# A change to a kernel

A Trainium2 kernel in raw Bass. Each change is traced through the code before it is run; then its result is given, and at the end why.

## The inputs

From the reference program:

~~~python
D_MODEL = 1024
BATCH = 1
SEQ = 256
DEPTH = 2
GRID_W = 64
CTX_LEN = 256
EPS = 1e-6
NEG_INF = -1e30
D_A = 1024
K_A = 3
N_HEADS = 8
N_KV = 2
HEAD_DIM = 128
GROUP = N_HEADS // N_KV
Q_W = N_HEADS * HEAD_DIM
KV_W = N_KV * HEAD_DIM
WINDOW = 128
BLOCK = 128
ROPE_THETA = 10000.0
D_C = 1024
K_C = 4
LRU_BLOCKS = 8
LRU_BS = D_C // LRU_BLOCKS
LRU_C = 8.0
D_D = 1024
K_D = 31
N_BRANCH = 4
D_FF = -(-8 * D_MODEL // (3 * 256)) * 256
SPLIT_SIZES = (D_A, D_A, D_A, Q_W, KV_W, KV_W, D_C, D_C, D_D, D_D, N_BRANCH * D_MODEL)
N_IN = 3 * D_A + Q_W + 2 * KV_W + 2 * D_C + 2 * D_D + N_BRANCH * D_MODEL
kernel_name = 'hybrid_parallel_dit_block'
_drawn_inputs = setup_inputs
def setup_inputs(seed: int = 0) -> dict:
    key = jax.random.key(seed)
    ks = iter(jax.random.split(key, 40))
    f32 = jnp.float32
    def nrm(shape, scale):
        return jax.random.normal(next(ks), shape, f32) * scale
    u = jax.random.uniform(next(ks), (DEPTH, 2, D_C), f32, 0.9, 0.999)
    s = u ** (1.0 / LRU_C)
    lam = jnp.log(s) - jnp.log1p(-s)
    return {
        'x': nrm((BATCH, SEQ, D_MODEL), 1.0),
        'c': nrm((BATCH, D_MODEL), 1.0),
        'ctx': nrm((BATCH, CTX_LEN, D_MODEL), 1.0),
        'c_ctx': nrm((D_MODEL,), 1.0),
        'w_mod': nrm((DEPTH, D_MODEL, 6 * D_MODEL), 0.5 * D_MODEL ** -0.5),
        'b_mod': nrm((DEPTH, 6 * D_MODEL), 0.02),
        'g_mix': 1.0 + nrm((DEPTH, D_MODEL), 0.02),
        'w_in': nrm((DEPTH, D_MODEL, N_IN), D_MODEL ** -0.5),
        'conv_a': nrm((DEPTH, K_A, D_A), K_A ** -0.5),
        'sink': nrm((DEPTH, N_HEADS), 0.5),
        'conv_c': nrm((DEPTH, K_C, D_C), K_C ** -0.5),
        'conv_c_b': nrm((DEPTH, D_C), 0.02),
        'lru_wa': nrm((DEPTH, 2, LRU_BLOCKS, LRU_BS, LRU_BS), LRU_BS ** -0.5),
        'lru_ba': nrm((DEPTH, 2, D_C), 0.02),
        'lru_wx': nrm((DEPTH, 2, LRU_BLOCKS, LRU_BS, LRU_BS), LRU_BS ** -0.5),
        'lru_bx': nrm((DEPTH, 2, D_C), 0.02),
        'lru_lam': lam,
        'conv_d': nrm((DEPTH, K_D, D_D), K_D ** -0.5),
        'conv_d_b': nrm((DEPTH, D_D), 0.02),
        'ln_d_g': 1.0 + nrm((DEPTH, D_D), 0.02),
        'ln_d_b': nrm((DEPTH, D_D), 0.02),
        'w_a_out': nrm((DEPTH, D_A, D_MODEL), D_A ** -0.5),
        'w_b_out': nrm((DEPTH, Q_W, D_MODEL), Q_W ** -0.5),
        'w_c_out': nrm((DEPTH, D_C, D_MODEL), D_C ** -0.5),
        'w_d_out': nrm((DEPTH, D_D, D_MODEL), D_D ** -0.5),
        'w_out': nrm((DEPTH, D_MODEL, D_MODEL), D_MODEL ** -0.5),
        'g_ffn': 1.0 + nrm((DEPTH, D_MODEL), 0.02),
        'w_ffn_in': nrm((DEPTH, D_MODEL, 2 * D_FF), D_MODEL ** -0.5),
        'w_ffn_out': nrm((DEPTH, D_FF, D_MODEL), D_FF ** -0.5),
        'g_final': 1.0 + nrm((D_MODEL,), 0.02),
    }
def setup_inputs(seed=0):
    import zlib
    import numpy as np
    out = dict(_drawn_inputs(seed))
    spreads = {}
    factors = {'g_mix': 3.714,
     'sink': 8.0,
     'lru_ba': 48.656,
     'lru_bx': 37.798,
     'conv_d_b': 38.489,
     'ln_d_g': 64.0,
     'ln_d_b': 64.0,
     'g_ffn': 7.502,
     'g_final': 8.419,
     'conv_c_b': 3.563}
    for name, (base, spread) in spreads.items():
        noise = np.random.default_rng([zlib.crc32(name.encode()), seed]).standard_normal(out[name].shape)
        drawn = base * np.exp(spread * noise) if base else spread * noise
        out[name] = jnp.asarray(drawn.astype(out[name].dtype))
    for name, factor in factors.items():
        out[name] = (out[name] * factor).astype(out[name].dtype)
    return out
~~~

## The kernel

This version passes the check below. Parts that the changes do not touch are left out, as marked.

~~~python
from contextlib import ExitStack
import numpy as np
import concourse.bass as bass
from concourse import mybir
P = 128
F32 = mybir.dt.float32
F32R = mybir.dt.float32r
ALU = mybir.AluOpType
ACT = mybir.ActivationFunctionType
AX = mybir.AxisListType
ds = bass.ds
DEPTH = 2
D = 1024
KC = D // P
NX = 256
NC = 256
NT = NX + NC
HEADS, KVH, HD = 8, 2, 128
# ... lines 19 to 28 left out
HALF = SLAB // 2
SHORT = FF_PARTS[-1] * P
LAST_OUT = f"ff_out{len(FF_PARTS) - 1}"
# ... lines 32 to 35 left out
UNIT_AT = {at: w for w, at in enumerate((name, i) for name, lo, hi in UNIT_RUN for i in range(lo, hi))}
# ... lines 37 to 68 left out
STAGES = [("c_in", 8), ("kv", 2), ("q", 4), ("d_in", 8), ("c_out", 8), ("b_out", 8), ("a_cu", 8), ("a_b", 4),
# ... lines 70 to 72 left out
LAYER_SLABS = sum(n for _, n in STAGES)
# ... lines 74 to 81 left out
def unit_column(w, c):
    at = 0
    for lo, hi in UNIT_BATCHES:
        both = [x for x in range(lo, hi) if unit_vectors(x) == 2]
        if lo <= w < hi:
            return at + 16 * (w - lo if c == 0 else hi - lo + w - lo)
        at += 16 * (hi - lo + len(both))
# ... lines 89 to 92 left out
def pair_base(layer, stage):
    n = layer * LAYER_SLABS
    for name, k in STAGES:
        if name == stage:
            return n // 2
# ... lines 98 to 104 stand in the diff
        self.names = names.split()
        self.base = base
    def at(self, n, name):
        return n * len(self.names) + (self.base + self.names.index(name) + 1)
def build(nc, stream, modw, lruw, xT, cT, prm, rope, consts, outT):
    with ExitStack() as ctx:
# ... lines 111 to 122 left out
        S, SR = sb_and_rounded("S", KC * NT)
        G = sb("G", KC * GW)
        CD = sb("CD", KC * NT)
# ... lines 126 to 129 left out
        TMP, TMPR = sb_and_rounded("TMP", 7 * NT)
# ... lines 131 to 145 left out
        PS = ctx.enter_context(nc.psum_tensor("PS", [P, 8, 512], F32))
# ... lines 147 to 153 left out
        KT = [tmp(0), tmp(1)]
        KH = [SR[:, t * NT:(t + 1) * NT] for t in range(2)]
        KL = [TMPR[:, t * NT:(t + 1) * NT] for t in range(2)]
# ... lines 157 to 163 left out
        QH = [SR[:, (2 + s) * NT:(3 + s) * NT] for s in range(2)]
        QL = [TMPR[:, (2 + s) * NT:(3 + s) * NT] for s in range(2)]
# ... lines 166 to 178 left out
        def row(t, j, w=NT, a=0):
            return t[:, j * NT + a:j * NT + a + w] if isinstance(j, int) else t[:, ds(j * NT + a, w)]
# ... lines 181 to 201 left out
        def bank(b, w=NT, a=0):
            return PS[:, b, a:a + w]
# ... lines 204 to 216 left out
        lo_done = [[sem(f"lo_done{h}_{s}") for s in range(2)] for h in range(2)]
# ... lines 218 to 231 left out
        def stage_sems(l):
            a = {}
            def st(name, names=""):
                a[name] = Steps(sem(f"{name}_{l}"), names)
            def both(name, names, turns):
                a[name] = Steps(sem(name), names) if l == 0 else Steps(L[0][name].sem, names, turns * len(names.split()))
# ... lines 238 to 252 left out
            both("cf_a", "ru sq th", KC)
            both("cf_v", "u0 u1 u2 u3 p", KC)
            both("ci_a", "r0 r1 i0 i1 t0 t1 a0 a1", KC)
            both("ci_s", "s0 s1", KC)
            both("ci_v", "iu0 iu1 w0 w1", KC)
            both("ci_r", "b0 b1 h0 h1 rec y", KC)
            st("ci_h", "zh")
            st("ci_l", "zl")
            st("ci_p", "gates")
            st("ac_a", "c" if l else "c zh")
            st("ac_v", "c0 c1 c2" if l else "c0 c1 c2 zl")
            st("cd")
            both("bz_h", "z", KC)
            both("bz_l", "z", KC)
            both("ab_a", "z0 z1", KC // 2)
            st("ab_v", "p0 l0 l1" if l else "e0 e1 p0 p1 l0")
            for nm in ("co", "ao", "do"):
                both(f"{nm}_a", "sg", KC)
            st("bo_a", "sg")
            both("ao_v", "t", KC)
            both("do_v", "t", KC)
            st("bo_v", "s")
            again("kv_a", "c0 sw v0 v1 x0 x1 h0 h1")
            again("kv_v", "a0 a1 b0 s0 b1 s1 vl l0 l1")
            st("q_a", "sw x0 x1" if l == 0 else "sw")
            st("q_v", "a0 b0 s0 b1 s1")
            ctx_unit = l == 0
# ... lines 280 to 286 stand in the diff
            tiles = range(KC)
            again("ln_v", " ".join([f"a{k}" for k in tiles[1:]] + ["mu"] + [f"c{k}" for k in tiles] + [f"v{k}" for k in tiles[1:]]
                                + ["rstd", "n0"]
# ... lines 290 to 292 left out
            st("ln_h")
            st("ln_l")
            st("pad_v")
            st("ws_a")
            st("ws_v")
            for nm in ("wo", "fo"):
                st(f"{nm}_v", "x0")
            for f in range(len(FF_PARTS)):
                both(f"fi{f}_a", "sg zh", FF_PARTS[f])
                both(f"fi{f}_v", "p z", FF_PARTS[f])
# ... lines 303 to 312 left out
            for s in range(2):
                e.wait_ge(tile_done[s], 2 * pair_base(l, stage))
        def out_of(e, l, stage, n):
# ... lines 316 to 321 stand in the diff
            return 2 if l == 0 else 1
        @block.sync
        def _(sp):
            def load(n, s, words=SLAB):
                sp.dma_start(RAW[:, s * SLAB:s * SLAB + words], slab_of(stream, n)[:, 0:words]).then_inc(raw_loaded[s], 16)
            def load_unit(w):
# ... lines 328 to 330 left out
                elif w == 1:
# ... lines 332 to 348 left out
            for l in range(DEPTH):
# ... lines 350 to 354 left out
                sp.dma_start(CD[:, :], lruw[l]).then_inc(lru_loaded, 16)
# ... lines 356 to 372 left out
                if l == 0:
                    units = {pair_base(0, name) + i - (w == 0): w for (name, i), w in UNIT_AT.items()}
# ... lines 375 to 381 left out
            for j in range(4):
                part = slice(j * KC // 4 * NX, (j + 1) * KC // 4 * NX)
                sp.wait_ge(fin_v, 1 + NX // P + (j + 1) * KC // 4)
                sp.dma_start(outT[:, part], CD[:, part]).then_inc(out_stored, 16)
            sp.wait_ge(out_stored, 64)
        @block.gpsimd
        def _(pool):
# ... lines 389 to 440 left out
        def _(pe):
# ... lines 442 to 449 left out
            def products(s, t, z, w, k, nk=KC):
                zh, zl, at = z
# ... lines 452 to 506 left out
            def stage(l, name, ops, nk=KC, before=None, pairs=None, ready=None):
                b = pair_base(l, name)
                first, end = pairs or (0, dict(STAGES)[name] // 2)
# ... lines 510 to 646 left out
            for l in range(DEPTH):
# ... lines 648 to 654 left out
                def gates(n):
# ... lines 656 to 658 left out
                    for g in range(4):
                        last = mm(bank(4 + g), CD[:, n * NT + g * P:n * NT + (g + 1) * P], tmp(n % 2), True, True)
# ... lines 661 to 667 left out
                b = pair_base(l, "kv")
# ... lines 669 to 680 left out
                        last.then_inc(tile_done[1], 1)
                units = 3 if l == 0 else 2
                dv, da, dp = a["di_v"], a["di_a"], a["di_p"]
# ... lines 684 to 689 stand in the diff
                        mm(bank(4 + u), QH[s][:, block], KL[kv], False, False)
                        last = mm(bank(4 + u), QL[s][:, block], KH[kv], False, True)
                    else:
                        for q in range(2):
                            block, out = slice(NX + q * P, NX + (q + 1) * P), bank(6, NC, q * NC)
                            mm(out, QH[s][:, block], KH[kv][:, NX:NT], True, False)
                            mm(out, QH[s][:, block], KL[kv][:, NX:NT], False, False)
                            last = mm(out, QL[s][:, block], KH[kv][:, NX:NT], False, True)
                    last.then_inc(a["di_s"].sem, 1)
                def turn(n, u):
# ... lines 700 to 702 left out
                    last.then_inc(dp.sem, 1)
                PTHS = TMPR[:, 5 * NT:7 * NT].rearrange("p (u k t) -> p u k t", u=2, k=4)
                PTLS = PADR[:, 0:2 * NT].rearrange("p (u k t) -> p u k t", u=2, k=4)
                def weigh(n, which, kv):
                    first = which == "o01"
                    pe.wait_ge(da.sem, da.at(n, "t1" if first else "t2"))
                    out = bank(7, 2 * P, 0 if first else NX).rearrange("p (u t) -> p u t", u=2)
                    def keys(t, r):
                        return t[:, :, r] if first else t[:, 0].rearrange("p (q r) t -> p q r t", q=2)[:, :, r]
                    chunks = [(r, r if first else 2 + r) for r in range(4 if first else 2)]
                    for r, c in chunks:
                        mm(out, values(4, kv, c), keys(PTHS, r), r == 0, False)
                        mm(out, values(6, kv, c), keys(PTHS, r), False, False)
                    pe.wait_ge(a["di_l"].sem, a["di_l"].at(n, "p1" if first else "p2"))
                    for r, c in chunks:
                        last = mm(out, values(4, kv, c), keys(PTLS, r), False, r == len(chunks) - 1)
                    last.then_inc(dp.sem, 1)
# ... lines 720 to 723 left out
                pe.wait_ge(a["kv_v"].sem, a["kv_v"].at(0, "l1"))
                pe.wait_ge(a["ci_r"].sem, a["ci_r"].at(KC - 1, "h1"))
                for u in range(2):
                    scores(0, u, 0, 0)
# ... lines 728 to 739 stand in the diff
                        for done in range(done, steps):
                            t, k = divmod(done, KC)
                            if done == KC // 2:
                                second_half(b + n // 2, s)
                            last = products(s, t, H, W, k)
# ... lines 745 to 756 stand in the diff
                for s in range(2):
                    slab(b, s, [(H, W), (Z, W)], order=(1, 0) if s and l == 0 else (0, 1), halves=1)
                stage(l, "b_out", [(H, W), (Z2 if l else Z, W)], before=lambda k: pe.wait_ge(a["bz_l"].sem, a["bz_l"].at(k, "z")))
# ... lines 760 to 800 left out
        def _(act):
            def fn(out, in_, f, **kw):
                return nc.scalar.activation(out, in_, f, **kw)
            def high(m, s, halves=range(2), half=HALF):
                act.wait_ge(raw_loaded[s], 16 * m + 16)
                for h in halves:
                    x = slice(s * SLAB + h * half, s * SLAB + (h + 1) * half)
                    fn(WH[:, x], RAW[:, x], ACT.Copy).then_inc(hi_done[s], 1)
# ... lines 809 to 816 left out
            def mod_copy(q, u):
                act.wait_ge(mod_used[1], u + 1)
                fn(MROW[q % 2], bank(5 + q % 2, NX), ACT.Copy).then_inc(mod_copied, 1)
# ... lines 820 to 850 left out
            def stage_and_squares(l, name, after, nm, w):
                b, end = pair_base(l, name), (l, name) == (DEPTH - 1, STAGES[-1][0])
# ... lines 853 to 874 left out
            def unscaled_high(l, rows, shifts=False):
                a, vectors = L[l], range(seqs_of(l))
                if shifts:
                    act.wait_ge(a["mod_v"].sem, a["mod_v"].at(0, "a2" if l else "a3"))
                    for c in vectors:
                        fn(ushift(HH, c), shift_of(c), ACT.Copy).then_inc(a["un_h"].sem, 1)
# ... lines 881 to 938 left out
            for l in range(DEPTH):
# ... lines 940 to 949 left out
                ks = a["kv_a"]
                b = pair_base(l, "c_in")
                fa, fv = a["cf_a"], a["cf_v"]
                def front(n):
                    s, m = n % 2, b + n // 2
                    act.wait_ge(tile_done[s], 2 * m + 1)
                    fn(padded(n, 2), seqs(bank(2 * s), 2), ACT.Copy).then_inc(fa.sem, 1)
# ... lines 957 to 981 left out
                def z_high(n):
                    act.wait_ge(a["ci_r"].sem, a["ci_r"].at(n, "y"))
                    fn(row(ZH, n, W), lru(n, 5, W), ACT.Copy).then_inc(a["ci_h"].sem, 1)
                for n in range(KC):
# ... lines 986 to 989 left out
                    high(m + 1, s)
# ... lines 991 to 995 left out
                def swapped(source, home):
                    for q in range(4):
                        to, at = slice(32 * q, 32 * q + 32), slice(32 * (q ^ 1), 32 * (q ^ 1) + 32)
                        last = fn(PS[to, home, 0:NT].rearrange("p (t n) -> p t n", t=2), source[at, :, 0:NX], ACT.Copy)
                    return last
                b = pair_base(l, "kv")
                tiles(b, 0)
                for t in range(2):
                    fn(KR[t], bank(t), ACT.Copy).then_inc(*((slab_out[0], 1) if t else (ks.sem, 1)))
                act.wait_ge(slab_out[1], b + 1)
                high(b + 1, 0)
# ... lines 1007 to 1009 left out
                act.wait_ge(ks.sem, ks.at(0, "c0"))
                out_of(act, l, "kv", 0)
                swapped(CD[:, 4 * NT:6 * NT].rearrange("p (t n) -> p t n", t=2), 6).then_inc(ks.sem, 1)
                act.wait_ge(a["ci_l"].sem, KC - 1)
                tiles(b, 1)
                for t in range(2):
                    fn(row(SR, 4 + t), bank(2 + t), ACT.Copy).then_inc(ks.sem, 1)
                high(b + 1, 1)
                roots(KC - 1)
# ... lines 1019 to 1024 stand in the diff
                    return body
                def q_in(n, s, m):
                    qs = a["q_a"].sem
                    if n == 0:
# ... lines 1029 to 1034 stand in the diff
                            fn(row(CD, 2 * n + t, NC, NX), bank(2 * s + t, NC, NX), ACT.Copy).then_inc(qs, 1)
                b = pair_base(l, "q")
                act.wait_ge(a["kv_v"].sem, a["kv_v"].at(0, "a1"))
# ... lines 1038 to 1057 stand in the diff
                    sm = 14 * u
                    act.wait_ge(dv.sem, dv.at(n, f"n{u}"))
                    if u < 2:
                        fn(seqs(bank(4 + u), 2) if l and n == 0 else PR[u], seqs(bank(4 + u), 2), ACT.Exp, scale=SCALE, bias=SM[:, sm + 4:sm + 5],
                           accum_out=SM[:, sm + 6:sm + 7]).then_inc(da.sem, 1)
                    else:
                        for q in range(2):
                            fn(PR[0][:, q], bank(6, NC, q * NC), ACT.Exp, scale=SCALE,
                               bias=SM[:, sm + 4 + q:sm + 5 + q], accum_out=SM[:, sm + 6 + q:sm + 7 + q]).then_inc(da.sem, 1)
                    act.wait_ge(dv.sem, dv.at(n, f"f{u}"))
                    q = 2 if u == 2 else 1
                    fn(SM[:, sm + 8:sm + 8 + q], SM[:, sm + 8:sm + 8 + q], ACT.Exp).then_inc(da.sem, 1)
                tiles(b + 1, 1)
                high(b + 2, 1)
                for u in range(2):
                    probs(0, u)
                if l == 0:
                    z_high(KC - 1)
# ... lines 1076 to 1081 stand in the diff
                        if u == 2:
                            act.wait_ge(dp.sem, dp.at(n, "o01"))
                        if (n, u) == (0, 1):
                            act.wait_ge(a["ci_l"].sem, KC)
                        fn(PTH[u % 2], bank(4 + u), ACT.Copy).then_inc(da.sem, 1)
                    for u in range(2):
                        if n > 0:
# ... lines 1089 to 1094 stand in the diff
                    turned(1)
                    if units == 3:
                        turned(2)
# ... lines 1098 to 1106 stand in the diff
                        high(m + 1, s)
                b = pair_base(l, "d_in")
# ... lines 1109 to 1118 stand in the diff
                        high(m + 1, s)
                        all_out(act, l, "c_out")
                        gate("co")(n, s, m)
                        fn(row(ZH, n, W, NX), row(CD, n, W), ACT.Copy).then_inc(a["bz_h"].sem, 1)
                else:
                    stage(l, "c_out", gate("co"), some=(0, 3))
                    b = pair_base(l, "c_out") + 3
                    tiles(b, 0)
# ... lines 1127 to 1133 stand in the diff
                    gate("co")(KC - 1, 1, b)
                    high(b + 1, 1)
                stage(l, "b_out", gate("bo"))
                def a_cu(n, s, m):
                    sa, sv = a["ac_a"], a["ac_v"]
                    fn(tmp(s, 0, W), bank(2 * s, W), ACT.Copy).then_inc(sa.sem, 1)
                    if l:
                        return
                    act.wait_ge(sv.sem, sv.at(n, "c2"))
                    fn(row(ZH, n, W), tmp(2 + s, 0, W), ACT.Copy).then_inc(sa.sem, 1)
                stage(l, "a_cu", a_cu)
                def a_b(n, s, m):
                    for t in range(2):
# ... lines 1147 to 1150 left out
                        fn(row(ZH, 2 * n + t, W), bank(6 + t, W) if l else tmp(2 * s + t, 0, W), ACT.Copy).then_inc(a["ab_a"].sem, 1)
# ... lines 1152 to 1154 left out
                for k in range(KC):
                    act.wait_ge(lv.sem, lv.at(0, f"c{k}"))
                    fn(padded(k, C), seqs(row(CD, k, W), C), ACT.Square).then_inc(la.sem, 1)
# ... lines 1158 to 1166 left out
                for k in range(KC):
                    act.wait_ge(lv.sem, max(lv.at(0, f"n{k}"), lv.at(0, f"s{k - 2}") if k > 1 else 0))
                    fn(bank(5 + k % 2, W), row(CD, k, W), ACT.Sigmoid, bias=par(l, "ln_b", k)).then_inc(la.sem, 1)
# ... lines 1170 to 1188 left out
                for k in range(KC):
                    act.wait_ge(lv.sem, lv.at(0, f"s{k}"))
                    fn(row(ZH, k, W), row(CD, k, W), ACT.Copy).then_inc(a["ln_h"].sem, 1)
# ... lines 1192 to 1196 left out
                for s in range(2):
                    if s:
                        act.wait_ge(tile_done[s], 2 * b + 1)
                        for k in range(KC - 1):
                            out_of(act, l, "d_out", k)
                            fn(row(ZH, k, W), row(S, k, W), ACT.Copy).then_inc(a["ws_a"].sem, 1)
# ... lines 1203 to 1210 left out
                fn(row(ZH, KC - 1, W), row(S, KC - 1, W), ACT.Copy).then_inc(a["ws_a"].sem, 1)
# ... lines 1212 to 1220 left out
                turns = (3, 5) if l else (5, 6)
# ... lines 1222 to 1224 left out
                fn(tmp(1, 0, W), bank(7, W), ACT.Copy).then_inc(a["un_h"].sem, 1)
                if l:
                    table(ACT.Sigmoid)
                for f in range(len(FF_PARTS)):
                    fa, fv = a[f"fi{f}_a"], a[f"fi{f}_v"]
                    def ff_in(n, s, m):
                        fn(tmp(s, 0, W), bank(2 * s, W), ACT.Sigmoid).then_inc(fa.sem, 1)
                        act.wait_ge(fv.sem, fv.at(n, "z"))
                        fn(row(HH, n, W), bank(7, W), ACT.Copy).then_inc(fa.sem, 1)
                    def unscaled_in(m):
# ... lines 1235 to 1241 left out
                        fn(row(HH, 0, W), bank(7, W), ACT.Copy).then_inc(fa.sem, 1)
# ... lines 1243 to 1253 left out
        def _(dve):
            V = nc.vector
            def tt(out, x, y, op):
                return V.tensor_tensor(out, x, y, op)
# ... lines 1258 to 1261 left out
            MUL, ADD, SUB, MAX = ALU.mult, ALU.add, ALU.subtract, ALU.max
            def stage(l, name, body, some=None, opening=None):
# ... lines 1264 to 1285 left out
                else:
                    turn = b + hi == pair_base(l, LAST_OUT)
# ... lines 1288 to 1354 left out
                dve.wait_ge(lv.sem, lv.at(0, "p0"))
# ... lines 1356 to 1376 left out
            for l in range(DEPTH):
# ... lines 1378 to 1398 left out
                if l == 0:
# ... lines 1400 to 1408 left out
                    for p in range(KC // 2):
                        dve.wait_ge(mod_cols, p + 1)
                        for c in range(2):
                            tt(MOD[:, c * 48:c * 48 + 16].rearrange("p (h n) -> p h n", h=2)[:, :, 2 * p:2 * p + 2],
                               PS[:, 4, 0:32].rearrange("p (h n c) -> p c h n", h=2, c=2)[:, c, :, 2 * p:2 * p + 2],
                               par(l, "b_mod", 0, 16).rearrange("p (h n) -> p h n", h=2)[:, :, 2 * p:2 * p + 2], ADD).then_inc(mv.sem, 1)
                        dve.wait_ge(mv.sem, mv.at(0, f"m1_{p}"))
                        for c in range(2):
                            stt(AMP[:, c * KC + 2 * p:c * KC + 2 * p + 2], MOD[:, c * 48 + 8 + 2 * p:c * 48 + 10 + 2 * p], 1.0,
                                par(l, "g_mix", 2 * p, 2), ADD, MUL).then_inc(mv.sem, 1)
# ... lines 1419 to 1422 left out
                        def first_low(k, c):
                            dve.wait_ge(na, KC + 1 + 2 * k + c + 1)
                            stt(row(HL, k, NX, c * NX), row(S, k, NX, c * NX), MOD[:, c * 48 + k:c * 48 + k + 1],
                                row(HH, k, NX, c * NX).bitcast(F32), ADD, SUB).then_inc(nh, 1)
# ... lines 1427 to 1442 left out
                def norm(nm, which, shift, c_all):
# ... lines 1444 to 1453 left out
                    def lows(k):
                        for c in [c for c in range(c_all) if not on_gpsimd(k, c, c_all)]:
                            dve.wait_ge(na, KC + 1 + k * c_all + c + 1)
                            stt(row(rest, k, NX, c * NX), scratch(nm, k, c, c_all),
                                MOD[:, c * 48 + shift + k:c * 48 + shift + k + 1],
                                row(rounded, k, NX, c * NX).bitcast(F32), ADD, SUB).then_inc(nh, 1)
# ... lines 1460 to 1481 left out
                def lows(n):
                    s, m = n % 2, b + n // 2
                    for h in range(2):
                        dve.wait_ge(hi_done[s], 2 * m + (h + 1))
                        x = slice(s * SLAB + h * HALF, s * SLAB + (h + 1) * HALF)
                        tt(WL[:, x], RAW[:, x], WH[:, x].bitcast(F32), SUB).then_inc(lo_done[h][s], 1)
                def front(n):
# ... lines 1489 to 1500 left out
                    stt(padded(n, C), seqs(tmp(4, 0, W), C), 1.0 / GELU_A, seqs(bank(2 * s + 1, W), C), ADD, MUL).then_inc(fv.sem, 1)
                def gelu(n):
                    s = n % 2
                    dve.wait_ge(fa.sem, fa.at(n, "th"))
                    stt(padded(n, C), seqs(tmp(4, 0, W), C), 1.0, seqs(bank(2 * s + 1, W), C), ADD, MUL).then_inc(slab_out[s], 1)
                def weights(n):
                    for d in range(2):
                        dve.wait_ge(aa.sem, aa.at(n, f"i{d}"))
                        u, i = tmp(n % 2), lru(n, 2 * d + 1)
                        stt(seqs(i, 2), seqs(i, 2), 1.0, seqs(u, 2) if d else ctx_first(u), ADD, MUL).then_inc(av.sem, 1)
                def sums(n):
                    for d in range(2):
# ... lines 1513 to 1515 left out
                        stt(x, lru(n, 6 + d), 1.0, x, ADD, MUL).then_inc(av.sem, 1)
                def driven(n, d):
                    return bank(4 + d) if n == KC - 1 else lru(n, 2 * d + 1)
                def drives(n):
                    for d in range(2):
                        dve.wait_ge(a["ci_s"].sem, a["ci_s"].at(n, f"s{d}"))
                        dve.wait_ge(av.sem, av.at(n, f"w{d}"))
                        tt(driven(n, d), lru(n, 2 * d + 1), lru(n, 2 * d), MUL).then_inc(ar.sem, 1)
                def scans(n):
                    for d in range(2):
# ... lines 1526 to 1529 left out
                        V.tensor_tensor_scan(h, c, x, 0.0, MUL, ADD).then_inc(ar.sem, 1)
                def outputs(n):
                    dve.wait_ge(ar.sem, ar.at(n, "h1"))
                    tt(seqs(lru(n, 0, W), C), ctx_first(lru(n, 4))[:, 0:C], seqs(lru(n, 5, W), C), ADD).then_inc(ar.sem, 1)
# ... lines 1534 to 1560 left out
                def gated(which, first=False, at=0):
                    def body(n, s, m):
                        sa = a[which + "_a"]
                        dve.wait_ge(sa.sem, sa.at(n, "sg"))
                        if first:
                            tt(row(S, n, W), tmp(at + s, 0, W), bank(2 * s + 1, W), MUL).then_inc(slab_out[s], 1)
                        else:
                            sv = a[which + "_v"]
                            dve.wait_ge(slab_out[1 - s], m + (1 + s))
                            tt(bank(7, W), tmp(s, 0, W), bank(2 * s + 1, W), MUL).then_inc(sv.sem, 1)
                            dve.wait_ge(sv.sem, sv.at(n, "t"))
                            tt(row(S, n, W), row(S, n, W), bank(7, W), ADD).then_inc(slab_out[s], 1)
                    return body
                def cosines(sa, sv, n, s, out):
# ... lines 1575 to 1587 stand in the diff
                dve.wait_ge(av.sem, av.at(KC - 1, "iu1"))
                for t in range(2):
                    if t == 0:
                        dve.wait_ge(a["kv_a"].sem, a["kv_a"].at(0, "c0"))
                    else:
                        out_of(dve, l, "kv", 0)
                    tt(KT[t][:, 0:NX], KR[t][:, 0:NX], COS, MUL).then_inc(kv.sem, 1)
                turned(kv, ks, 0, 6, lambda t: KT[t][:, 0:NX])
# ... lines 1596 to 1623 stand in the diff
                    q = 2 if u == 2 else 1
                    return (SM[:, 14 * u + 2 * j:14 * u + 2 * j + q] for j in range(7))
                def maxima(n, u):
                    sink = par(l, "sink", n)
# ... lines 1628 to 1630 left out
                    mx, mm_, nm, _, es, _, _ = scalars(u)
                    dve.wait_ge(a["di_s"].sem, a["di_s"].at(n, f"s{u}"))
                    if u < 2:
                        far = bank(4 + u, P, (1 - u) * P)
                        step(tt(far, far, TRI[u], ADD), f"k{u}")
# ... lines 1636 to 1640 left out
                    ts(es, mm_, -1.0, sink, MUL, ADD).then_inc(dv.sem, 1)
                def normalised(n, u):
# ... lines 1643 to 1645 left out
                    _, _, _, dn, es, d2, rd = scalars(u)
                    dve.wait_ge(da.sem, da.at(n, f"e{u}"))
                    step(tt(d2, dn, es, ADD), f"d{u}")
# ... lines 1649 to 1667 left out
                def turned_low(n, u):
                    dve.wait_ge(da.sem, da.at(n, f"t{u}"))
                    tt(PTL[u % 2], bank(4 + u), PTH[u % 2].bitcast(F32), SUB).then_inc(a["di_l"].sem, 1)
                def d_in_slab(n, s, m):
# ... lines 1672 to 1692 left out
                    dve.wait_ge(da.sem, da.at(n, "th"))
                    stt(padded(n, C), padded(n, C), 1.0, seqs(bank(2 * s, W), C), ADD, MUL).then_inc(slab_out[s], 1)
# ... lines 1695 to 1697 left out
                def conv_d(taps):
                    sv = a["cd"].sem
                    for i, k in taps:
                        for t in range(2):
# ... lines 1702 to 1705 left out
                            if k > 0:
                                dve.wait_ge(sv, 2 * conv_order().index((i, k - 1)) + t + 1)
# ... lines 1708 to 1711 left out
                            ins.then_inc(sv, 1)
                all_out(dve, l, "c_out")
                b = pair_base(l, "c_out")
                for n in range(KC):
                    s, m = n % 2, b + n // 2
                    conv_d(conv_taps("c_out", n))
                    if n == KC - 1 and l == 0:
                        for k in range(KC):
                            dve.wait_ge(a["bz_h"].sem, a["bz_h"].at(k, "z"))
                            z_low(k, W, row(CD, k, W)).then_inc(a["bz_l"].sem, 1)
                    dve.wait_ge(tile_done[s], 2 * m + 2)
                    gated("co", first=True)(n, s, m)
                    if l:
                        dve.wait_ge(a["bz_h"].sem, a["bz_h"].at(n, "z"))
                        z_low(n, W, row(CD, n, W), NX).then_inc(a["bz_l"].sem, 1)
# ... lines 1727 to 1729 left out
                for n in range(KC):
# ... lines 1731 to 1737 left out
                    tt(part, tmp(s, 0, W), bank(2 * s + 1, W), MUL).then_inc(slab_out[s], 1)
                    conv_d(taps[-1:])
                    dve.wait_ge(slab_out[s], m + 2)
                    tt(row(S, n, W), row(S, n, W), part, ADD).then_inc(a["bo_v"].sem, 1)
# ... lines 1742 to 1744 left out
                for n in range(KC):
                    s, m = n % 2, b + n // 2
                    sa, sv, taps = a["ac_a"], a["ac_v"], conv_taps("a_cu", n)
# ... lines 1748 to 1750 left out
                    dve.wait_ge(sa.sem, sa.at(n, "c"))
# ... lines 1752 to 1754 left out
                    for k in range(TAPS_A):
                        if k == 0:
                            dve.wait_ge(slab_out[s], m + 2)
                        else:
                            dve.wait_ge(sv.sem, sv.at(n, f"c{k - 1}"))
# ... lines 1760 to 1763 left out
                        (stt(o, src, w, acc, MUL, ADD) if k else ts(o, src, w, None, MUL)).then_inc(sv.sem, 1)
                        conv_d(taps[2 + k:3 + k])
                    conv_d(taps[2 + TAPS_A:])
                    if l == 0:
                        dve.wait_ge(sa.sem, sa.at(n, "zh"))
                        z_low(n, W, tmp(2 + s, 0, W)).then_inc(sv.sem, 1)
                all_out(dve, l, "a_b")
                b = pair_base(l, "a_b")
                for n in range(KC // 2):
                    s, m = n % 2, b + n // 2
                    sa, sv, taps = a["ab_a"], a["ab_v"], conv_taps("a_b", n)
                    conv_d(taps[:3])
                    dve.wait_ge(tile_done[s], 2 * m + 2)
                    if l:
                        dve.wait_ge(a["ac_v"].sem, a["ac_v"].at(2 * n + 1, "c2"))
                        if n > 0:
                            dve.wait_ge(sv.sem, sv.at(n - 1, "l1"))
                        for t in range(2):
                            tt(bank(6 + t, W), bank(2 * s + t, W), row(S, 2 * n + t, W, NX), MUL)\
                                .then_inc(*((slab_out[s], 1) if t else (sv.sem, 1)))
                    else:
                        dve.wait_ge(a["ac_v"].sem, a["ac_v"].at(2 * n + 1, "zl"))
                        for t in range(2):
                            tt(tmp(2 * s + t, 0, W), row(ZH, 2 * n + t, W).bitcast(F32), row(ZL, 2 * n + t, W).bitcast(F32), ADD)\
                                .then_inc(sv.sem, 1)
                        for t in range(2):
                            dve.wait_ge(sv.sem, sv.at(n, f"e{t}"))
                            tt(tmp(2 * s + t, 0, W), bank(2 * s + t, W), tmp(2 * s + t, 0, W), MUL).then_inc(sv.sem, 1)
                    conv_d(taps[3:5])
                    for t in range(2):
                        dve.wait_ge(sa.sem, sa.at(n, f"z{t}"))
                        z_low(2 * n + t, W, bank(6 + t, W) if l else tmp(2 * s + t, 0, W))\
                            .then_inc(*((slab_out[s], 1) if t and l == 0 else (sv.sem, 1)))
# ... lines 1797 to 1886 left out
                def added_and_summed(name, gt, after, nm):
# ... lines 1888 to 1890 left out
                    end = KC - 1 if nm == "n2" else KC - 3
# ... lines 1892 to 1946 left out
                        dve.wait_ge(fa.sem, fa.at(n, "zh"))
# ... lines 1948 to 1969 left out
                        dve.wait_ge(fa.sem, fa.at(0, "zh"))
# ... lines 1971 to 1998 left out
    at = dict(zip(("a_b", "a_c", "a_u", "q", "k", "v", "r_g", "r_u", "d_v", "d_g", "gl"),
                  np.cumsum([0, D, D, D, D, 256, 256, D, D, D, D])))
# ... lines 2001 to 2078 left out
~~~

## The check

Each version is built for the chip and then run in the instruction-level simulator with its race detector on. The run must end, and the outputs must be finite and agree with the reference within bounds. A version can fail by a data race, a semaphore race, a deadlock, NaN or inf, wrong values, a read of memory that it has not written, or a refusal by the build. The simulator fills memory that was never written with NaN and refuses most reads of bytes that still belong to an earlier tile.

## Change 1, to the kernel above

~~~diff
--- before.py
+++ after.py
@@ -98,7 +98,8 @@
         n += k
     raise KeyError(stage)
 ATTENTION = [[("t0", 8), ("t1", 10), ("o01", 13), ("t2", 13), ("o2", 16)],
-             [("t0", 11), ("t1", 13), ("o01", 16)]]
+             [("t0", 10), ("t1", 12), ("o01", 16)]]
+LATE = 3
 class Steps:
     def __init__(self, sem, names, base=0):
         self.sem = sem
@@ -280,7 +281,8 @@
             st("di_qs")
             both("di_ql", "q", KC)
             st("di_l", "p0 p1 p2" if ctx_unit else "p0 p1")
-            st("di_a", "p0 e0 p1 e1 t0 " + ("p2a p2 e2 " if ctx_unit else "") + "t1 " + ("t2 " if ctx_unit else "") + "zh th")
+            st("di_a", "p0 e0 p1 e1 t0 " + ("p2a p2 e2 " if ctx_unit else "") + "t1 " + ("t2 " if ctx_unit else "") + "th")
+            both("di_z", "z", KC)
             st("di_v", "k0 m0 s0 n0 f0 k1 m1 s1 n1 f1 d0 r0 q0 d1 r1 q1 " + ("m2 s2 n2 f2 d2 r2 q2a q2" if ctx_unit else ""))
             st("di_s", " ".join(f"s{u}" for u in range(2 + ctx_unit)))
             st("di_p", " ".join(x for x, _ in ATTENTION[l] if x[0] in "to"))
@@ -316,6 +318,8 @@
             e.wait_ge(slab_out[n % 2], pair_base(l, stage) + n // 2 + 2)
         def swap_home(l, n):
             return 6 if l and n == 3 else 6 + n % 2
+        def head_query(l, n):
+            return bank(swap_home(l, 0), NX) if l and n == 0 else row(CD, n, NX if l else NT)
         def residual_of(name):
             return "wo" if name == "w_out" else "fo"
         def seqs_of(l):
@@ -684,6 +688,8 @@
                 def scores(n, u, kv, s):
                     if u == 0:
                         pe.wait_ge(a["di_ql"].sem, a["di_ql"].at(n, "q"))
+                    if n > 0:
+                        pe.wait_ge(a["di_l"].sem, a["di_l"].at(n - 1, f"p{u}"))
                     if u < 2:
                         block = slice(u * P, (u + 1) * P)
                         mm(bank(4 + u), QH[s][:, block], KH[kv], True, False)
@@ -728,12 +734,15 @@
                 b = pair_base(l, "d_in")
                 for n in range(HEADS):
                     kv, s = n // (HEADS // KVH), n % 2
-                    parts = list(ATTENTION[l])
+                    turns, (late, end) = list(ATTENTION[l][:-1]), ATTENTION[l][-1]
                     if n == 0:
-                        parts = [("s2", 4)] + parts if units == 3 else parts
+                        if units == 3:
+                            turns = [("s2", 4)] + turns[:2] + [(x, end - 1) for x, _ in turns[2:]]
                     else:
+                        turns = [("late", LATE)] + turns
                         for u in range(units):
                             scores(n, u, kv, s)
+                    parts = turns + [(late, end)] * (n == HEADS - 1)
                     begin(b + n // 2, s, 1)
                     done = 0
                     for x, steps in parts + [("", 2 * KC)]:
@@ -745,12 +754,16 @@
                             if k == KC - 1:
                                 last.then_inc(tile_done[s], 1)
                         done = steps
-                        if x and x[0] == "s":
+                        if x == "s2":
                             pe.wait_ge(a["q_v"].sem, a["q_v"].at(2, "s1"))
                             scores(n, 2, kv, s)
+                        elif x == "late":
+                            if n == 1 and l:
+                                pe.wait_ge(a["q_v"].sem, a["q_v"].at(2, "s1"))
+                            weigh(n - 1, late, (n - 1) // (HEADS // KVH))
                         elif x:
                             if n == 0 and x == "o01":
-                                pe.wait_ge(a["q_v"].sem, a["q_v"].at(2 if l else 3, "s1"))
+                                pe.wait_ge(a["q_v"].sem, a["q_v"].at(3, "s1"))
                             turn(n, int(x[1])) if x[0] == "t" else weigh(n, x, kv)
                 stage(l, "c_out", [(H, W), (Z, W)], before=lambda k: pe.wait_ge(a["ci_l"].sem, k + 1), pairs=(0, 3))
                 b = pair_base(l, "c_out") + 3
@@ -1019,6 +1032,10 @@
                 act.wait_ge(av.sem, av.at(KC - 1, "iu1"))
                 for t in range(2):
                     fn(KT[t][:, NX:NT], KR[t][:, NX:NT], ACT.Copy).then_inc(ks.sem, 1)
+                act.wait_ge(a["kv_v"].sem, a["kv_v"].at(0, "s1"))
+                act.wait_ge(ks.sem, ks.at(0, "x1"))
+                for t in range(2):
+                    fn(KH[t], KT[t], ACT.Copy).then_inc(ks.sem, 1)
                 def gate(which, at=0):
                     def body(n, s, m):
                         fn(tmp(at + s, 0, W), bank(2 * s, W), ACT.Sigmoid).then_inc(a[which + "_a"].sem, 1)
@@ -1029,6 +1046,8 @@
                         act.wait_ge(a["kv_v"].sem, a["kv_v"].at(0, "s1"))
                     if n > 1:
                         act.wait_ge(a["q_v"].sem, a["q_v"].at(2 if n == 3 and l else n - 2, "s1"))
+                    if n == 2 and l:
+                        act.wait_ge(a["di_ql"].sem, a["di_ql"].at(0, "q"))
                     swapped(PS[:, 2 * s:2 * s + 2, :], swap_home(l, n)).then_inc(qs, 1)
                     if l == 0:
                         for t in range(2):
@@ -1038,20 +1057,16 @@
                 dv, da, dp = a["di_v"], a["di_a"], a["di_p"]
                 units = 3 if l == 0 else 2
                 def stage_q(n, s):
-                    fn(row(SR, 2 + s, W), row(CD, n, W), ACT.Copy).then_inc(a["di_qs"].sem, 1)
+                    fn(row(SR, 2 + s, W), head_query(l, n), ACT.Copy).then_inc(a["di_qs"].sem, 1)
                 for n in range(3):
                     tiles(b + n // 2, n % 2)
                     if l:
                         high(b + n // 2 + 1, n % 2, range(1))
                     q_in(n, n % 2, b + n // 2)
+                    if n == 1:
+                        act.wait_ge(a["q_v"].sem, a["q_v"].at(0, "s1" if l else "s0"))
+                        stage_q(0, 0)
                     high(b + n // 2 + 1, n % 2, range(l, 2))
-                    if n == 0:
-                        act.wait_ge(ks.sem, ks.at(0, "x1"))
-                        for t in range(2):
-                            fn(KH[t], KT[t], ACT.Copy).then_inc(ks.sem, 1)
-                    if n == 1:
-                        act.wait_ge(a["q_v"].sem, a["q_v"].at(0, "s0"))
-                        stage_q(0, 0)
                     if n == 2:
                         table(ACT.Exp)
                 def probs(n, u):
@@ -1076,6 +1091,10 @@
                 q_in(3, 1, b + 1)
                 if l > 0:
                     z_high(KC - 1)
+                def head_out(n):
+                    act.wait_ge(dp.sem, dp.at(n, "o2" if units == 3 else "o01"))
+                    act.wait_ge(a["di_qs"].sem, n + 1)
+                    fn(row(CD, n, W), bank(7, W), ACT.Copy).then_inc(a["di_z"].sem, 1)
                 def d_in(n, s, m, more=True):
                     def turned(u):
                         act.wait_ge(dp.sem, dp.at(n, f"t{u}"))
@@ -1089,6 +1108,8 @@
                             probs(n, u)
                     if more:
                         stage_q(n + 1, 1 - s)
+                    if n > 0:
+                        head_out(n - 1)
                     turned(0)
                     if units == 3:
                         probs(n, 2)
@@ -1098,9 +1119,6 @@
                     if l > 0:
                         tiles(m, s)
                         high(m + 1, s)
-                    act.wait_ge(dp.sem, dp.at(n, "o2" if units == 3 else "o01"))
-                    act.wait_ge(a["di_qs"].sem, n + 1)
-                    fn(row(CD, n, W), bank(7, W), ACT.Copy).then_inc(da.sem, 1)
                     tiles(m, s)
                     fn(padded(n, C), seqs(bank(2 * s + 1, W), C), ACT.Tanh, scale=0.5).then_inc(da.sem, 1)
                     if l == 0:
@@ -1109,10 +1127,11 @@
                 act.wait_ge(a["q_v"].sem, a["q_v"].at(2, "s1"))
                 for n in range(KC):
                     d_in(n, n % 2, b + n // 2, more=n < KC - 1)
+                head_out(KC - 1)
                 table(ACT.Sigmoid)
                 if l:
                     b = pair_base(l, "c_out")
-                    act.wait_ge(da.sem, da.at(KC - 1, "zh"))
+                    act.wait_ge(a["di_z"].sem, a["di_z"].at(KC - 1, "z"))
                     for n in range(KC):
                         s, m = n % 2, b + n // 2
                         tiles(m, s)
@@ -1127,7 +1146,7 @@
                     high(b + 1, 0)
                     gate("co")(KC - 2, 0, b)
                     act.wait_ge(tile_done[1], 2 * b + 1)
-                    act.wait_ge(da.sem, da.at(KC - 1, "zh"))
+                    act.wait_ge(a["di_z"].sem, a["di_z"].at(KC - 1, "z"))
                     for k in range(KC):
                         fn(row(ZH, k, W), row(CD, k, W), ACT.Copy).then_inc(a["bz_h"].sem, 1)
                     tiles(b, 1)
@@ -1575,13 +1594,13 @@
                     for t in range(2):
                         dve.wait_ge(sa.sem, sa.at(n, f"x{t}" if "x0" in sa.names else "sw"))
                         tt(out(t), bank(2 * s + t, NX), COS, MUL).then_inc(*((slab_out[s], 1) if t else (sv.sem, 1)))
-                def turned(sv, sa, n, home, out):
+                def turned(sv, sa, n, home, out, total=None):
                     dve.wait_ge(sa.sem, sa.at(n, "sw"))
                     for t in range(2):
                         turn = bank(home, NX, t * NX)
                         tt(turn, turn, SIN, MUL).then_inc(sv.sem, 1)
                         dve.wait_ge(sv.sem, sv.at(n, f"b{t}"))
-                        tt(out(t), out(t), turn, ADD).then_inc(sv.sem, 1)
+                        tt((total or out)(t), out(t), turn, ADD).then_inc(sv.sem, 1)
                 b = pair_base(l, "kv")
                 kv, ks = a["kv_v"], a["kv_a"]
                 dve.wait_ge(rope_loaded, 16)
@@ -1596,28 +1615,30 @@
                 for t in range(2):
                     dve.wait_ge(ks.sem, ks.at(0, f"v{t}"))
                     tt(row(SR, 6 + t), bank(2 + t), row(SR, 4 + t).bitcast(F32), SUB).then_inc(*((slab_out[1], 1) if t else (kv.sem, 1)))
+                for t in range(2):
+                    dve.wait_ge(ks.sem, ks.at(0, f"h{t}"))
+                    tt(KL[t], KT[t], KH[t].bitcast(F32), SUB).then_inc(kv.sem, 1)
                 def query(n, t):
                     return row(CD, 2 * n + t, NX)
                 def q_low(n):
                     s = n % 2
                     dve.wait_ge(a["di_qs"].sem, n + 1)
-                    tt(QL[s][:, 0:W], row(CD, n, W), QH[s][:, 0:W].bitcast(F32), SUB).then_inc(a["di_ql"].sem, 1)
+                    tt(QL[s][:, 0:W], head_query(l, n), QH[s][:, 0:W].bitcast(F32), SUB).then_inc(a["di_ql"].sem, 1)
                 b = pair_base(l, "c_in")
                 for n in range(3):
-                    if n == 2:
+                    if n == 2 and l == 0:
                         q_low(0)
                     dve.wait_ge(tile_done[n % 2], 2 * (pair_base(l, "q") + n // 2) + 2)
                     cosines(a["q_a"], a["q_v"], n, n % 2, lambda t: query(n, t))
-                    turned(a["q_v"], a["q_a"], n, swap_home(l, n), lambda t: query(n, t))
+                    turned(a["q_v"], a["q_a"], n, swap_home(l, n), lambda t: query(n, t),
+                           lambda t: head_query(l, n)[:, 0:NX] if t == 0 and n == 0 else query(n, t))
+                    if n == 1 and l:
+                        q_low(0)
                     if n == 0:
                         drives(KC - 1)
                     if n == l:
                         scans(KC - 1)
                         outputs(KC - 1)
-                    if n == 1:
-                        for t in range(2):
-                            dve.wait_ge(ks.sem, ks.at(0, f"h{t}"))
-                            tt(KL[t], KT[t], KH[t].bitcast(F32), SUB).then_inc(kv.sem, 1)
                 dv, da = a["di_v"], a["di_a"]
                 units = 3 if l == 0 else 2
                 def scalars(u):
~~~

### Trace

1. The hunks in order.
 - `ATTENTION[1]` moves to 10, 12, 16, and `LATE = 3` is new.
 - `di_a` loses `zh`; a new `di_z` has one step per head.
 - `head_query` gives bank 6 columns 0:256 for layer 1 head 0, else a CD row.
 - `scores` gains a wait on `di_l` at n-1, `p{u}`.
 - The PE loop moves each head's last weigh into the next head.
 - The `q_v` wait for late work is split by layer.
 - The KH copies move ahead of the q stage on ACT.
 - `q_in(2)` in layer 1 waits on `di_ql`.
 - `stage_q` reads `head_query` and comes before `high`.
 - `head_out` replaces the bank 7 copy; the bz waits use `di_z`.
 - On DVE, `turned` gets `total`, KL moves before q, and layer 1's `q_low(0)` moves to n == 1.

2. `di_p` counts. Layer 0 names are t0 t1 o01 t2 o2. Head 0 issues s2 (no increment), t0, t1, o01 at 15 and t2 at 15: counts 1 to 4. Head 1 issues late o2(0): count 5, which is `at(0,"o2")`. Then t0(1) is 6. Head 7 issues its own o2 at step 16: 40. Layer 1 is t0 t1 o01: head 0 gives 1, 2, late o01(0) gives 3, t0(1) gives 4, and the last is 24. Every count matches its name. The kv argument `(n - 1) // 4` gives head 3's values when it is weighed inside head 4.

3. Can late weigh data be overwritten? Layer 1 o01(n-1) reads both PTH and PTL slots. ACT rewrites PTH[0] after `dp.at(n,"t0")` = 3n+1, and o01(n-1) is 3n. DVE rewrites PTL[0] only after ACT's t0 of head n. In layer 0 o2(n-1) reads slot 0 and is 5n, with t0(n) at 5n+1. Safe in both.

4. Bank 7. Layer 0 o01(n) writes it after `da.at(n,"t1")`; ACT issues `head_out(n-1)` before `turned(0)` and `turned(1)`, and the Trainium skill gives ScalarE a strict FIFO. Layer 1 late o01(n-1) waits for t1(n-1), which follows `head_out(n-2)` on ACT. `head_out` waits for the last weigh, so both halves are complete in layer 0. The two halves are separate groups: o01 is finished before o2 opens, so clearing the written bits loses no partial sum.

5. Bank 7 also holds swap results. Layer 0 homes are 6, 7, 6, 7. Head 0's o01 waits for `q_v.at(3,"s1")`, which covers n = 3. Layer 1 homes are 6, 7, 6, 6; its first bank 7 write is late in head 1, behind `q_v.at(2,"s1")`, past n = 1. Head 0's s2 in bank 6 keeps its wait on 2. These close.

6. Banks 4 to 6 between heads. Formerly the weigh's `di_l` wait preceded the next scores on PE. That wait now comes later, so scores(n,u) could overwrite a transpose still being read. The added line waits for p{u} of head n-1, an increment on the DVE subtraction, which itself waited for ACT's t{u}. Both readers of bank 4+u are done. For u = 2 in layer 0, t2(n-1) was issued in head n-1, so p2 can arrive: no cycle.

7. QH and QL slots. `stage_q(n+1)` writes the slot of head n-1 after `probs(n,1)`. Its dv wait implies scores(n,1), later on PE than scores(n-1,2), except that head 0's s2 is inside its products, still before scores(1,0). Slot reuse holds.

8. Layer 1 bank 6. DVE makes b0 in bank 6 0:256, waits b0, then writes s0 there from CD row 0 plus bank 6: one PSUM input, fp32 output, legal. b1 uses 256:512. ACT waits `q_v.at(0,"s1")`, then stages. DVE's `q_low(0)` waits `di_qs` 1 and reads one PSUM input. ACT's swapped(2) writes bank 6 after `di_ql.at(0,"q")`. All bank 6 uses are ordered. `q_low(0)` needs ACT's n = 1 staging, which needs only DVE's n = 0; q_in(2) needs `q_low(0)`, before DVE's n = 2: no deadlock.

9. Does early `q_low(0)` hit live data? QL[0] is TMP row 2, and scans(7) and outputs(7) now follow it. The definition of `lru` is left out, so its disjointness from row 2 cannot be read. QH row 2 was already written unordered with those scans. Nothing printed shows a clash.

10. KH and KL moves. `kv_a` order is x0 x1 h0 h1, as issued. `kv_v` order is vl, l0, l1, as issued. KH waits s1 and x1 before reading KT. KL writes over KT in place if TMPR is TMP's view; DVE waits each h{t} first, so ACT has read it. ACT reaches h without needing a later DVE step: DVE's q work already waited for `q_in(0)`, issued after this point. PE still waits for l1.

11. CD rows. `head_out(n)` writes row n. It waits `di_qs` n+1, and dp implies scores(n), which waited for `di_ql` of n, so DVE has read the row. For head 0 in layer 1, CD row 0's reader is DVE's s0, earlier still.

12. Progress. `head_out(n-1)` waits for PE step 3 of head n; `stage_q(n+1)` and `probs(n,0..1)` precede it on ACT, so DVE is not starved. Head n's high weights were made in head n-2. For n = 0 ACT skips it; after n = 7 it runs before c_out. Head 0's o01 wait on q 3 is met by `q_in(3)`, before ACT's loop.

13. The removed dp wait before Tanh. `padded(n)` could now be written while a weigh reads PTLS, PADR 0:1024. PTLS is rewritten each head while earlier padded rows must survive for `conv_d`, so rows 0 to 6 must be disjoint. Row 7 depends on an unprinted definition; `G`, KC*GW wide, looks like its home.

14. `di_z`: layer 1 base is 8, `at(7,"z")` = 16, reached after 16 copies. Both bz waits follow `head_out(7)`. No printed reader names `di_a` zh; `fi` and `ac` zh are other families.

15. No fault is found on the printed lines. The riskiest access is the next scores into banks whose transposes DVE may still read, closed by `a["di_l"].at(n - 1, f"p{u}")`. The residue is the unprinted place of `lru` and `padded`. The forecast is a pass.

Verdict before the run: it passes the check (chance of passing: 80 in 100).

### Result

The version passed the check. It also gave the right result on a Trainium2 chip.

## Why change 1 passed

A near version failed with a data race:

~~~text
PsumBankConflict: PSUM bank conflict (core 0): Activation READ(PS) and the earlier DVE WRITE(PS) both use PSUM bank 6, partitions 0-31, and nothing orders them: the earlier instruction is DVE instruction #1668 and engine Activation is only synchronized with DVE instructions through #1667.
Prior Instruction I-17223 : DVE TensorTensor out=[dt.float32@PS_set+3328:[[4096, 128], [1, 256]]] in=[dt.float32@PS_set+3328:[[4096, 128], [1, 256]], dt.float32@ROPE_set+256:[[512, 128], [1, 256]]] op=AluOpType.mult  update:S[q_v_1]++1
[cut]
~~~

From that version to this one:

~~~diff
--- before.py
+++ after.py
@@ -1065,5 +1065,5 @@
                     q_in(n, n % 2, b + n // 2)
                     if n == 1:
-                        act.wait_ge(a["q_v"].sem, a["q_v"].at(0, "s0"))
+                        act.wait_ge(a["q_v"].sem, a["q_v"].at(0, "s1" if l else "s0"))
                         stage_q(0, 0)
                     high(b + n // 2 + 1, n % 2, range(l, 2))
~~~

The riskiest new access is ACT reading head 0's query from PSUM in layer 1. `head_query` puts it in `bank(swap_home(l, 0), NX)`, bank 6 columns 0 to 255. `turned` uses the other half of the same bank: after the `s0` add it runs `tt(turn, turn, SIN, MUL)` with t = 1, on columns 256 to 511, and then `s1`.

With the near version's wait on `s0`, `stage_q(0, 0)` may read the first half while DVE writes the second. The message names that write: `PS_set+3328` is 6 * 512 + 256, count 256, `op=AluOpType.mult`, updating `q_v_1`. ACT was synchronised through #1667, likely the `s0` add, and the conflict is with #1668. The ACT read is likely `stage_q(0, 0)`; the shown part does not print it.

`a["q_v"].at(0, "s1" if l else "s0")` places the read after both halves. Layer 0 can keep `s0`, because its query is a CD row. The next overwrite of bank 6, `swapped` for n = 2, waits for `di_ql`, so it follows the read in `q_low(0)`.

The deciding rule is the message's, and the Trainium skill's page "PSUM — Partial Sum Buffer" agrees: different engines must be ordered by bank and quadrant, even on disjoint columns.

The trace in hindsight. The forecast was right. Step 8 decided it: it places `s0` in bank 6 0:256 and `b1` in 256:512, and quotes the wait on `q_v.at(0,"s1")`. It closes the real risk, though it does not spell out that `s0` would order the bytes and leave `b1` in the same bank unordered.

Recounting confirms `di_p` at 5, 6 and 40 in layer 0 and 3, 4 and 24 in layer 1, and `di_z` at 16. 

Step 9 rested on the unprinted `lru`, and step 13 on the unprinted `padded` plus a guess about `G`. The pass settles both for the simulator: no race was found there. The chip run shows a right result, without proving every ordering.

To carry over. When a change lets a second engine read a value straight from a PSUM bank, check that the read is ordered with every access by the producer to any column of that bank and quadrant, not only with the write of the columns read, and that the next access there by another engine, a read included, is ordered after the last reader.
